# Transformer layer with latent attention, Fourier mixing and gated convolutional feed-forward

A Trainium2 kernel in Tile, and a series of changes to it. Each change is traced through the code, then its result is given.

The kernel runs a short (512) and a long (1024) sequence through normalisation, an input projection, latent attention beside Fourier mixing, an output projection and a gated feed-forward part with a convolution. Matrix operands are split into a high and a low F32R part, and mostly three products of the parts are summed in PSUM. Nearly all SBUF data sits in 51 slots of 4 KiB under the tag `pg`; PSUM has four one-bank tiles `ps` and two two-bank tiles `ps2`. The long gate/up products and `Down` use a seven-product block scheme, and the left operands of `Down` pass through the DRAM tiles `left[p]`, whose stores wait in `pending` until `flush`. Tile places the semaphores from the order of accesses in the code and gives each tile a slot at its first write.

## The inputs

The reference program's inputs, by name, type and shape:

~~~text
x_prompt: float32 [1, 1024, 1024]
x_sample: float32 [1, 512, 1024]
g_pre_mix: float32 [1, 1024]
w_in: float32 [1, 1024, 1056]
g_q: float32 [1, 256]
w_uq: float32 [1, 256, 768]
g_kv: float32 [1, 256]
w_ukv: float32 [1, 256, 1024]
w_fnet: float32 [1, 4, 128, 128]
w_out: float32 [1, 1024, 1024]
g_post_mix: float32 [1, 1024]
g_pre_ffn: float32 [1, 1024]
w_gate: float32 [1, 1024, 2816]
w_up: float32 [1, 1024, 2816]
conv_w: float32 [1, 3, 2816]
conv_b: float32 [1, 2816]
w_down: float32 [1, 2816, 1024]
g_post_ffn: float32 [1, 1024]
~~~

## The kernel

This version passes the check below. Parts that the changes do not touch are left out, as marked.

~~~python
import math
from contextlib import ExitStack
import concourse.bass as bass
import concourse.tile as tile
from concourse import mybir
from concourse.masks import make_identity
from concourse._compat import with_exitstack
F32 = mybir.dt.float32
F32R = mybir.dt.float32r
AF = mybir.ActivationFunctionType
ALU = mybir.AluOpType
AX = mybir.AxisListType
PSUM = bass.MemoryType.PSUM
DRAM = bass.MemoryType.DRAM
P = 128
D = 1024
KT = D // P
S_LONG = 1024
S_SHORT = 512
HEADS = 8
NOPE = 64
ROPE = 32
LORA = 256
GROUPS = 4
D_FF = 2816
NJ = D_FF // P
EPS = 1e-6
ORDER = (7, 0, 1, 2, 3, 4, 5, 6)
ATTN_SCALE = 1.0 / math.sqrt(NOPE + ROPE)
NPG = 51
# ... lines 31 to 42 left out
):
# ... lines 44 to 46 left out
    sb = ctx.enter_context(tc.tile_pool(name="sb", bufs=1))
    psp = ctx.enter_context(tc.tile_pool(name="psp", bufs=1, space=PSUM))
    dr = ctx.enter_context(tc.tile_pool(name="dr", bufs=1, space=DRAM))
    uid = [0]
    def nm(base):
        uid[0] += 1
        return f"{base}_{uid[0]}"
    def pg(shape, dt, base):
        return sb.tile(shape, dt, tag="pg", bufs=NPG, name=nm(base))
    def small(base, n=1, bufs=8):
        return sb.tile([P, n], F32, tag=f"sm_{base}", bufs=bufs, name=nm(base))
    def ps1(base):
        return psp.tile([P, 512], F32, tag="ps", bufs=4, name=nm(base))
    def ps2(base):
        return psp.tile([P, 1024], F32, tag="ps2", bufs=2, name=nm(base))
    def f32(ap):
        return ap.bitcast(F32)
    mm = nc.tensor.matmul
    def load(dst, src):
        nc.sync.dma_start(dst, src)
    def store(dst, src):
        nc.sync.dma_start(dst, src)
    pending = [[], []]
    def store_later(dst, src):
        pending[1].append((dst, src))
    def flush(keep=0):
        pending[0] += pending[1][:0 if keep else len(pending[1])]
        for dst, src in pending[0]:
            store(dst, src)
        pending[:] = [pending[1] if keep else [], []]
    def split(hi, lo, src, lo_eng=None):
        nc.scalar.copy(hi, src)
        (lo_eng or nc.gpsimd).tensor_tensor(out=lo, in0=src, in1=f32(hi), op=ALU.subtract)
    ident = sb.tile([P, P], F32, name="ident")
    make_identity(nc, ident)
    sel = sb.tile([P, P], F32, name="sel")
    mhalf = sb.tile([P, 2], F32, name="mhalf")
    nc.vector.memset(mhalf, -0.5)
    mone = sb.tile([P, 1], F32, name="mone")
    nc.vector.memset(mone, -1.0)
    par = sb.tile([P, P], F32, name="par")
# ... lines 88 to 98 left out
    def finish_params(col, row, rows):
        pt0 = ps1("pt0")
        nc.tensor.transpose(pt0[:, 0:row], rows[0:row, :], ident[0:row, 0:row])
        nc.vector.tensor_copy(par[:, col:col + row], pt0[:, 0:row])
    def param(key, i):
        c = first_row[key] + i
        return par[:, c:c + 1]
    def rstd(ss, n, cols=1):
        v = small("v", cols)
        nc.vector.tensor_scalar(out=v, in0=ss, scalar1=1.0 / n, scalar2=EPS, op0=ALU.mult, op1=ALU.add)
        r = small("r", cols)
        nc.gpsimd.tensor_tensor(out=r, in0=v, in1=mhalf[:, 0:cols], op=ALU.pow)
        return r
    def transposed_split(blocks, col, gcol, base):
        pt = ps1(base)
        for b in range(4):
# ... lines 115 to 119 left out
    def seq(x, y, S, tdft, name):
# ... lines 121 to 124 left out
        q.mixT = dr.tile([D, S], F32, name=f"mixT_{name}")
        q.x1 = dr.tile([S, D], F32, name=f"x1_{name}")
# ... lines 127 to 131 left out
        return q
    def load_x(q, c, blocks=range(4)):
        xs = []
        for b in blocks:
# ... lines 136 to 140 left out
    def norm_x(xs):
        for xb in xs:
            junk = pg([P, D], F32, "junk")
            ss = small("ss")
            nc.scalar.activation(junk, xb, AF.Square, accum_out=ss)
            r = rstd(ss, D)
            nc.vector.tensor_scalar(out=xb, in0=xb, scalar1=r, scalar2=None, op0=ALU.mult)
    def prep_win(w, k, raw, eng):
        hi = pg([P, 1024], F32R, "winh")
        lo = pg([P, 1024], F32R, "winl")
        split(hi, lo, raw, eng)
        w.t.append((hi, lo))
    def load_win(k):
        raw = pg([P, 1024], F32, "winr")
        load(raw[:, 0:512], w_in[k * P:(k + 1) * P, 0:512])
        load(raw[:, 512:1024], w_in[k * P:(k + 1) * P, 544:1056])
        return raw
# ... lines 158 to 174 left out
    def transpose_x1(xs, k):
        return transposed_split(xs, k * P, param("pre", k), "hT")
# ... lines 177 to 185 left out
    def pair_out(wide):
        if wide:
            t = ps2("pc")
            return t[:, 0:512], t[:, 512:1024]
        return ps1("pc"), ps1("pf")
# ... lines 191 to 219 left out
    def key_rope(q, c, w, hT, cs4):
        pk = ps1("pk")
        for k in range(KT):
            mm(pk, w.kr[:, k, :], hT[k][:, 0, :], start=(k == 0), stop=False)
            mm(pk, w.kr[:, k, :], hT[k][:, 1, :], start=False, stop=(k == KT - 1))
        km = pg([P, 512], F32, "km")
        nc.vector.tensor_tensor(out=km, in0=pk, in1=cs4[:, c * 512:(c + 1) * 512], op=ALU.mult)
        return km
    def key_rope_finish(q, c, km):
        if q.kr is None:
            q.kr = pg([P, q.S], F32, "kr")
        pk2 = ps1("pk2")
        mm(pk2, sel, km, start=True, stop=True)
        nc.scalar.copy(q.kr[:, c * 512:(c + 1) * 512], pk2)
    def transpose_c(q, c, cb):
        for t in range(4):
            q.c[t][c] = transposed_split(cb, t * P, param("q", t) if t < 2 else param("kv", t - 2), "cT")
# ... lines 237 to 251 left out
    def fourier_load(q, n):
        raw = pg([P, 2, q.tdft.shape[3]], F32, "tr")
        load(raw, q.tdft[n])
        q.traw[n] = raw
    def fourier_table(q, n, eng=None):
        w = q.tdft.shape[3]
        if 4 * w <= 1024:
            t = pg([P, 2, 2, w], F32R, "th")
            th, tl = t[:, 0], t[:, 1]
        else:
            th = pg([P, 2, w], F32R, "th")
            tl = pg([P, 2, w], F32R, "tl")
        split(th, tl, q.traw[n], eng)
        q.tab[n] = (th, tl)
    def fourier_operand(q, key):
        eh = pg([P, 2, 512], F32R, "eh")
        el = pg([P, 2, 512], F32R, "el")
        split(eh, el, q.fold[key], nc.vector)
        q.ops[key] = (eh, el)
    def fourier_fold(q):
        a, b = q.fold["s", 0], q.fold["s", 1]
        for key, op in (("e", ALU.add), ("o", ALU.subtract)):
            t = q.fold[key] = pg([P, 2, 512], F32, "ff")
            nc.gpsimd.tensor_tensor(out=t, in0=a, in1=b, op=op)
    def fourier_positions(q, g):
        H, Q = q.S // 2, q.S // 4
# ... lines 278 to 280 left out
        py = [ps1("py"), ps1("py")]
        def products(i, cols, terms, first, last):
            o = py[i][:, cols]
            for z, (key, j, n, m, tc) in enumerate(terms):
                (eh, el), (th, tl) = q.ops[key], q.tab[n]
                a = first and z == 0
                mm(o, eh[:, j, gs], th[:, m, tc], start=a, stop=False)
                mm(o, eh[:, j, gs], tl[:, m, tc], start=False, stop=False)
                mm(o, el[:, j, gs], th[:, m, tc], start=False, stop=(last and z == len(terms) - 1))
# ... lines 290 to 309 left out
    def fourier_channels(q, g, w, y):
        S, H, Q = q.S, q.S // 2, q.S // 4
# ... lines 312 to 315 left out
        def product(o, i, yhi, ylo):
            mm(o, w.hi[:, i, gs], yhi, start=True, stop=False)
            mm(o, w.hi[:, i, gs], ylo, start=False, stop=False)
            mm(o, w.lo[:, i, gs], yhi, start=False, stop=True)
# ... lines 320 to 329 left out
        def stt(o, a, b, op):
            nc.vector.scalar_tensor_tensor(out=o, in0=a, scalar=norm, in1=b, op0=ALU.mult, op1=op)
        stt(fT[:, 0:H:2], pu[:, 0:Q], vs[:, 0:Q], ALU.subtract)
        stt(fT[:, 1:H:2], pu[:, Q:H], vs[:, Q:H], ALU.subtract)
# ... lines 334 to 337 left out
    def fourier_steps(q, w):
        y = [None] * GROUPS
        def positions(g):
            y[g] = fourier_positions(q, g)
        def channels(g):
            fourier_channels(q, g, w, y[g])
        steps = [lambda: positions(0)]
        for g in range(GROUPS):
            if g + 1 < GROUPS:
                steps.append(lambda g=g: positions(g + 1))
            steps.append(lambda g=g: channels(g))
        return steps
    def load_attention(ws, w, cols):
        for kt in range(2):
            raw = pg([P, HEADS, cols], F32, "wqkvr")
            load(raw, w[kt * P:(kt + 1) * P, :].rearrange("p (h c) -> p h c", h=HEADS))
            ws.append(raw)
    def prep_attention_kv(w, wkv):
        w.q, w.k, w.v = [], [], []
        for kt in range(2):
            raw = wkv[kt]
            t = pg([P, 2, HEADS, 64], F32R, "wv")
            split(t[:, 0], t[:, 1], raw[:, :, 64:128], nc.vector)
            w.v.append(t.rearrange("p t h c -> p t (h c)"))
            t = pg([P, 2, HEADS, 64], F32R, "wk")
            for d0, s0, n in ((0, ORDER[0], 1), (1, 0, HEADS - 1)):
                split(t[:, 0, d0:d0 + n], t[:, 1, d0:d0 + n], raw[:, s0:s0 + n, 0:64])
            w.k.append(t.rearrange("p t h c -> p t (h c)"))
    def prep_attention_q(w, wq):
        for kt in range(2):
            raw = wq[kt]
            arr = pg([P, HEADS, P], F32, "wqa")
            for odd in range(2):
                src = raw[:, odd::2, :]
                dst = arr[:, odd::2, :]
                n0, r0 = (0, 64) if odd else (64, 0)
                nc.vector.tensor_copy(dst[:, :, n0:n0 + 64], src[:, :, 0:64])
                nc.vector.tensor_copy(dst[:, :, r0:r0 + 32], src[:, :, 64:96])
                nc.vector.tensor_copy(dst[:, :, r0 + 32:r0 + 48], src[:, :, 80:96])
                nc.vector.tensor_copy(dst[:, :, r0 + 48:r0 + 64], src[:, :, 64:80])
            hi = pg([P, HEADS, P], F32R, "wqh")
            lo = pg([P, HEADS, P], F32R, "wql")
            split(hi, lo, arr)
            w.q.append((hi, lo))
        w.cs = []
        for i in range(2):
            t = pg([P, S_LONG], F32, "cs")
            load(t, t_rope[i])
            w.cs.append(t)
    def attention_values(q, w, blocks=None):
        for b in blocks or range(q.KB):
            c, s = b // 4, slice((b % 4) * P, (b % 4 + 1) * P)
            pv = ps1("pv")
            for kt in range(2):
                ct = q.c[2 + kt][c]
                mm(pv, ct[:, 0, s], w.v[kt][:, 0, :], start=(kt == 0), stop=False)
                mm(pv, ct[:, 0, s], w.v[kt][:, 1, :], start=False, stop=False)
                mm(pv, ct[:, 1, s], w.v[kt][:, 0, :], start=False, stop=(kt == 1))
            t = pg([P, 4, 4, 64], F32R, "vc")
            src = pv.rearrange("p (a b c) -> p a b c", a=4, b=2)
            nc.scalar.copy(t[:, :, 0:4:3, :], src)
            nc.vector.tensor_tensor(out=t[:, :, 1:3, :], in0=src, in1=f32(t[:, :, 0:4:3, :]), op=ALU.subtract)
            q.vc[b] = t.rearrange("p a b c -> p a (b c)")
    def attention_keys(q):
        S, C = q.S, q.C
        for odd in range(2):
            rows = slice(64, P) if odd else slice(0, 64)
            if C == 1:
                t = pg([P, 2, S], F32R, "kt")
                hi, lo = t[:, 0, :], t[:, 1, :]
            else:
                hi, lo = pg([P, S], F32R, "kt"), pg([P, S], F32R, "kt")
            nc.scalar.copy(hi[rows, :], q.kr[rows, :])
            nc.vector.tensor_tensor(out=lo[rows, :], in0=q.kr[rows, :], in1=f32(hi[rows, :]), op=ALU.subtract)
            q.ks.append((hi, lo))
    def project_k(q, w, i):
        for c in range(q.C):
            pk = ps1("pk")
            s0 = i * P
            for kt in range(2):
                ct = q.c[2 + kt][c]
                mm(pk, w.k[kt][:, 0, s0:s0 + P], ct[:, 0, :], start=(kt == 0), stop=False)
                mm(pk, w.k[kt][:, 0, s0:s0 + P], ct[:, 1, :], start=False, stop=False)
                mm(pk, w.k[kt][:, 1, s0:s0 + P], ct[:, 0, :], start=False, stop=(kt == 1))
            cc = slice(c * 512, (c + 1) * 512)
            for odd in (1, 0):
                rows = slice(0, 64) if odd else slice(64, P)
                hi, lo = q.ks[odd]
                nc.scalar.copy(hi[rows, cc], pk[rows, :])
                nc.vector.tensor_tensor(out=lo[rows, cc], in0=pk[rows, :], in1=f32(hi[rows, cc]), op=ALU.subtract)
    def project_q(q, w, h):
        S = q.S
        if q.C == 1:
            t = pg([P, 2, S], F32R, "qh")
            hi, lo = t[:, 0, :], t[:, 1, :]
        else:
            hi, lo = pg([P, S], F32R, "qh"), pg([P, S], F32R, "ql")
        for c in range(q.C):
            pq = ps1("pq")
            for kt in range(2):
                ct = q.c[kt][c]
                wh, wl = w.q[kt]
                mm(pq, wh[:, h, :], ct[:, 0, :], start=(kt == 0), stop=False)
                mm(pq, wh[:, h, :], ct[:, 1, :], start=False, stop=False)
                mm(pq, wl[:, h, :], ct[:, 0, :], start=False, stop=(kt == 1))
            cc = slice(c * 512, (c + 1) * 512)
            t = pg([P, 512], F32, "qt")
            nc.vector.tensor_tensor(out=t, in0=pq, in1=w.cs[h % 2][:, cc], op=ALU.mult)
            split(hi[:, cc], lo[:, cc], t, nc.vector if q.C == 1 else None)
        q.qt[h] = (hi, lo)
    def scores(q, h, c, b, pr):
        S = q.S
        qh, ql = q.qt[h]
        kh, kl = q.ks[h % 2]
        s = slice(c * 512 + b * P, c * 512 + (b + 1) * P)
        sc = ps2("sc")
        halves = [slice(i * 512, (i + 1) * 512) for i in range(q.C)]
        for st, mv, a, z in ((qh, kh, True, False), (qh, kl, False, False), (ql, kh, False, True)):
            for hs in halves:
                mm(sc[:, hs], st[:, s], mv[:, hs], start=a, stop=z)
        mx = small("mx")
        sm = small("sm")
        nc.vector.tensor_reduce(out=mx, in_=sc[:, 0:S], op=ALU.max, axis=AX.X, negate=True)
        nc.scalar.activation(pr, sc[:, 0:S], AF.Exp, bias=mx, scale=1.0, accum_out=sm)
        rs = small("rs")
        nc.gpsimd.tensor_tensor(out=rs, in0=sm, in1=mone, op=ALU.pow)
        nc.gpsimd.tensor_tensor(out=pr, in0=pr, in1=rs.to_broadcast([P, S]), op=ALU.mult)
    def transpose_p(q, prs, kb):
        pt = ps1("pt")
        for b in range(4):
            nc.tensor.transpose(pt[:, b * P:(b + 1) * P], prs[b][:, kb * P:(kb + 1) * P], ident)
        t = pg([P, 2, 512], F32R, "pT")
# ... lines 470 to 472 left out
    def values(q, h, kb, t, pa):
        st = q.vc[kb][:, h // 2, (h % 2) * P:(h % 2 + 1) * P]
        mm(pa, st, t[:, 0, :], start=(kb == 0), stop=False)
        mm(pa, st, t[:, 1, :], start=False, stop=(kb == q.KB - 1))
    def attention_finish(q, h, c, pa):
        rows, other = (slice(64, P), slice(0, 64)) if h % 2 else (slice(0, 64), slice(64, P))
        t = pg([P, 512], F32, "at")
        nc.scalar.copy(t[rows, :], pa[other, :])
        nc.vector.tensor_tensor(out=t[rows, :], in0=pa[rows, :], in1=t[rows, :], op=ALU.add)
        store(q.mixT[h * 64:(h + 1) * 64, c * 512:(c + 1) * 512], t[rows, :])
    def attention(seqs, w, late, hooks):
        units = [(q, h, c) for q in seqs for h in ORDER for c in range(q.C)]
        LAG = 4
# ... lines 486 to 537 left out
    def load_wout(k):
        raw = pg([P, D], F32, "wor")
        load(raw, w_out[k * P:(k + 1) * P, :])
        return raw
    def prep_wout(raw, eng=None):
        hi = pg([P, D], F32R, "woh")
        lo = pg([P, D], F32R, "wol")
        split(hi, lo, raw, eng)
        return hi, lo
    def broadcast_gain(g):
        t = pg([P, D], F32, "gb")
        load(t, g.to_broadcast([P, D]))
        return t
# ... lines 551 to 565 left out
    HALVES = (slice(0, 512), slice(512, 1024))
    def out_product(b, mt, w):
# ... lines 568 to 575 left out
        return pm
    def out_finish(q, c, b, pm, gb):
        t0 = c * 512 + b * P
        xb = pg([P, D], F32, "xb")
# ... lines 580 to 591 left out
        return m
    def out_block(q, c, b, mt, w, gb):
        return out_finish(q, c, b, out_product(b, mt, w), gb)
    def transpose_h2(q, c, hb):
        for k in range(KT):
            q.h2[k][c] = transposed_split(hb, k * P, param("ffn", k), "h2T")
    def tt(eng, o, a, b, op):
        eng.tensor_tensor(out=o, in0=a, in1=b, op=op)
    def combine_left(a11, a12, a21, a22, base, eng):
        s12, s34 = pg([P, 2, 512], F32, base), pg([P, 2, 512], F32, base)
        n = a11.shape[1]
        s = [t[:, i, 0:n] for t in (s12, s34) for i in range(2)]
        tt(eng, s[0], a21, a22, ALU.add)
        tt(eng, s[1], s[0], a11, ALU.subtract)
        tt(eng, s[2], a11, a21, ALU.subtract)
        tt(eng, s[3], a12, s[1], ALU.subtract)
        return s12, s34
    def combine_right(b11, b12, b21, b22, base, eng, eng2=None):
# ... lines 610 to 614 left out
        return t12, t34
    def operand(src, base, eng):
        t = pg([P, 2, 512], F32R, base)
        split(t[:, 0, :], t[:, 1, :], src, eng)
        return t
    NPAIR = NJ // 2
    A11, A12, A22, S1, S2, S3, S4 = range(7)
    left = [dr.tile([7, P, 768], F32, name=f"left_{p}") for p in range(NPAIR)]
    def load_weight(w, j):
        raw = pg([P, KT, P], F32, "wr")
        load(raw, w[:, j * P:(j + 1) * P].rearrange("(k p) c -> p k c", p=P))
        return raw
    def convolve(g, t, j, S):
        nc.scalar.activation(t, g, AF.Identity, scale=param("w1", j), bias=param("cb", j))
        nc.vector.scalar_tensor_tensor(out=t[:, 1:S], in0=g[:, 0:S - 1], scalar=param("w0", j), in1=t[:, 1:S], op0=ALU.mult, op1=ALU.add)
        nc.vector.scalar_tensor_tensor(out=t[:, 0:S - 1], in0=g[:, 1:S], scalar=param("w2", j), in1=t[:, 0:S - 1], op0=ALU.mult, op1=ALU.add)
        nc.scalar.activation(t, t, AF.Gelu_apprx_tanh)
    class ShortGateUp:
        AHEAD = 3
        def __init__(self, q):
            self.q = q
            self.order = [(kind, j) for j in range(NJ) for kind in "gu"]
            self.done = 0
            self.ready = {}
            self.pair = None
        def prepare(self, upto):
            while self.done < min(upto, len(self.order)):
                kind, j = key = self.order[self.done]
                raw = load_weight(w_gate if kind == "g" else w_up, j)
                hi = pg([P, KT, P], F32R, "wh")
                lo = pg([P, KT, P], F32R, "wl")
                split(hi, lo, raw, nc.vector if kind == "u" else nc.gpsimd)
                self.ready[key] = (hi, lo)
                self.done += 1
        def product(self, kind, j, o):
            self.prepare(self.order.index((kind, j)) + 1 + self.AHEAD)
            hi, lo = self.ready.pop((kind, j))
            for k in range(KT):
                for st, part in ((hi, 0), (hi, 1), (lo, 0)):
                    mm(o, st[:, k, :], self.q.h2[k][0][:, part, :], start=(k == 0 and st is hi and part == 0), stop=(k == KT - 1 and st is lo))
            return o
        def unit(self, j):
            S = self.q.S
# ... lines 658 to 673 left out
    class LongGateUp:
        def __init__(self, q):
            self.q = q
            self.a = [[None] * 4 for _ in range(7)]
            self.raw, self.w = {}, {}
            self.t = None
        def left(self, kk, hb):
            a = []
            for c in range(2):
                t = pg([P, 2, 512], F32, "ha")
                for i in range(2):
                    k = kk + 4 * i
                    pt = ps1("h2T")
                    for b in range(4):
                        nc.tensor.transpose(pt[:, b * P:(b + 1) * P], hb[c][b][:, k * P:(k + 1) * P], ident)
                    if i:
                        nc.vector.tensor_scalar(out=t[:, i, :], in0=pt, scalar1=param("ffn", k), scalar2=None, op0=ALU.mult)
                    else:
                        nc.scalar.activation(t[:, i, :], pt, AF.Copy, scale=param("ffn", k))
                a.append(t)
            s12, s34 = combine_left(a[0][:, 0, :], a[0][:, 1, :], a[1][:, 0, :], a[1][:, 1, :], "hs", nc.vector)
            self.parts = ((A11, a[0][:, 0, :]), (A12, a[0][:, 1, :]), (A22, a[1][:, 1, :]),
                          (S1, s12[:, 0, :]), (S2, s12[:, 1, :]), (S3, s34[:, 0, :]), (S4, s34[:, 1, :]))
        def left_operands(self, kk, n):
            for i, src in self.parts[n]:
                self.a[i][kk] = operand(src, "hl", nc.vector if i % 2 else nc.gpsimd)
        def fetch(self, j):
            if j < NJ and j not in self.raw:
                self.raw[j] = load_weight(w_gate, j), load_weight(w_up, j)
# ... lines 703 to 717 left out
        def product(self, o, i, w, start, stop):
            for kk in range(4):
                a, s = self.a[i][kk], slice(kk * P, (kk + 1) * P)
                for wp, ap in ((0, 0), (0, 1), (1, 0)):
                    mm(o, w[:, wp, s], a[:, ap, :], start=(start and kk == 0 and wp == 0 and ap == 0), stop=(stop and kk == 3 and wp == 1), skip_group_check=True)
        def unit(self, j, down=None):
            S = self.q.S
            flush()
            if down is not None:
                down.prepare(2)
            nxt = self.weight_steps(j + 1)
            w = self.w.pop(j)
# ... lines 730 to 733 left out
            uu = pg([P, S], F32, "uu")
            self.product(x, A11, w["b11"], True, True)
            nc.scalar.copy(m1, x)
            nxt[0]()
            self.product(y, S2, w["t2"], True, True)
            tt(nc.vector, u1, y, m1, ALU.add)
            nxt[1]()
            self.product(x, A12, w["b21"], False, True)
            nc.scalar.copy(g[:, 0:512], x)
            nxt[2]()
            z = ps1("mz")
            self.product(z, S1, w["t1"], True, True)
            nxt[3]()
            self.product(y, S3, w["t3"], False, True)
            u2 = m1
            tt(nc.vector, u2, y, m1, ALU.add)
            tt(nc.vector, uu[:, 512:S], z, u2, ALU.add)
            nxt[4]()
            v = ps1("mv")
            self.product(v, A22, w["t4"], True, True)
            tt(nc.vector, g[:, 512:S], v, u2, ALU.add)
            nxt[5]()
            self.fetch(j + 2)
            if down is not None:
                down.prepare(4)
            self.product(z, S4, w["b22"], False, True)
            nxt[6]()
            if down is not None:
                down.prepare(6)
                down.fetch(8)
            t = pg([P, S], F32, "t")
            convolve(g, t, j, S)
            tt(nc.vector, uu[:, 0:512], z, u1, ALU.add)
            tt(nc.vector, t, uu, t, ALU.mult)
            if j % 2 == 0:
                self.t = t
                return
            p, t1, t2 = j // 2, self.t, t
            s = combine_left(t1[:, 0:512], t2[:, 0:512], t1[:, 512:S], t2[:, 512:S], "sa", nc.vector)
            o = left[p].rearrange("i p c -> p i c")[:, :, 0:512]
            store_later(o[:, A11, :], t1[:, 0:512])
            store_later(o[:, A12:A22 + 1, :], t2.rearrange("p (i c) -> p i c", i=2))
            store_later(o[:, S1:S2 + 1, :], s[0])
            store_later(o[:, S3:S4 + 1, :], s[1])
    class Down:
        AHEAD = 9
        ORDER = (
            (S1, "t1", True), (S2, "t2", True), (A22, "t4", True), (A11, (0, 0), True), (A12, (1, 0), False), (S3, "t3", True), (S4, (1, 1), True),
        )
        def __init__(self, short, long):
            self.rows = [(long, b * P, 512 + b * P) for b in range(4)] + [(short, b * P, 256 + b * P) for b in range(2)]
            self.keys = [(n, p) for n in range(7) for p in range(NPAIR)]
            self.done = self.fetched = 0
            self.raw, self.ready, self.comb = {}, {}, {}
        def fetch(self, upto):
            while self.fetched < min(upto, len(self.keys)):
                n, p = key = self.keys[self.fetched]
                i, what, _ = self.ORDER[n]
                if p % 2 == 0:
                    self.raw["aw", n, p] = self.left(i, range(p, min(p + 2, NPAIR)), slice(0, 512), "raw")
                if p % 4 == 0:
                    self.raw["an", n, p] = self.left(i, range(p, min(p + 4, NPAIR)), slice(512, 768), "ran")
                rows = w_down[2 * p * P:(2 * p + 2) * P, :].rearrange("(i p) c -> p i c", p=P)
                if what == "t1":
                    t = pg([P, 2, 512], F32, "rb")
                    load(t, rows[:, 0, :].rearrange("p (h c) -> p h c", h=2))
                elif what == "t3":
                    t = pg([P, 2, 512], F32, "rb")
                    load(t, rows[:, :, 512:1024])
                else:
                    j, h = what if not isinstance(what, str) else (1, 1 if what == "t2" else 0)
                    t = pg([P, 512], F32, "rb")
                    load(t, rows[:, j, h * 512:(h + 1) * 512])
                self.raw["b", n, p] = t
                self.fetched += 1
        def left(self, i, ps, cols, base):
            ra = pg([P, len(ps), cols.stop - cols.start], F32, base)
            for z, p in enumerate(ps):
                load(ra[:, z, :], left[p][i, :, cols])
            return ra
        def both(self, ra, base):
            hi, lo = (pg(list(ra.shape), F32R, base) for _ in range(2))
            split(hi, lo, ra, nc.vector)
            return hi, lo
        def right(self, n, p, what):
            rb = self.raw.pop(("b", n, p))
            if not isinstance(what, str):
                return rb
            if what == "t3":
                tt(nc.vector, rb[:, 1, :], rb[:, 1, :], rb[:, 0, :], ALU.subtract)
                return rb[:, 1, :]
            if what == "t1" and p % 2 == 0:
                self.comb[p // 2] = pg([P, 2, 512], F32, "tc")
            t = self.comb[p // 2][:, p % 2, :]
            if what == "t1":
                tt(nc.vector, t, rb[:, 1, :], rb[:, 0, :], ALU.subtract)
            else:
                tt(nc.vector, t, rb, t, ALU.subtract)
            return t
        def prepare(self, upto):
            self.fetch(upto)
            while self.done < min(upto, len(self.keys)):
                n, p = self.keys[self.done]
                if p % 2 == 0:
                    self.wide = self.both(self.raw.pop(("aw", n, p)), "aw")
                if p % 4 == 0:
                    self.narrow = self.both(self.raw.pop(("an", n, p)), "an")
                w = operand(self.right(n, p, self.ORDER[n][1]), "bw", nc.gpsimd)
                self.ready[n, p] = ([t[:, p % 2, :] for t in self.wide], [t[:, p % 4, :] for t in self.narrow], w)
                self.done += 1
        def products(self, o, b, ops, start, stop):
            wide, narrow, w = ops
            (ah, al), s = (wide, b) if b < 4 else (narrow, b - 4)
            s = slice(s * P, (s + 1) * P)
            for st, wp in ((ah, 0), (ah, 1), (al, 0)):
                mm(o, st[:, s], w[:, wp, :], start=(start and st is ah and wp == 0), stop=(stop and st is al), skip_group_check=True)
        def banks(self):
            wide = ps2("po2")
            return [ps1("po") for _ in range(4)] + [wide[:, 0:512], wide[:, 512:1024]]
        def halves(self, base):
            t = [pg([P, 2, 512], F32, base) for _ in range(3)]
            return [t[b // 2][:, b % 2, :] for b in range(6)]
        def run(self):
            self.junk = pg([P, D], F32, "junk")
            last = 6
            blocks = (4, 5, 0, 1, 2, 3)
            for n in range(last):
                if self.ORDER[n][2]:
                    bk = self.banks()
                for p in range(NPAIR):
                    at = n * NPAIR + p
                    self.fetch(at + 3 + self.AHEAD if at else NPAIR - 1)
                    self.prepare(at + 1 + min(self.AHEAD, 6 + 2 * at))
                    ops = self.ready.pop((n, p))
                    for b in range(6):
                        self.products(bk[b], b, ops, self.ORDER[n][2] and p == 0, p == NPAIR - 1)
                    flush()
                    if n == 5 and p % 2 == 0:
                        self.start_first(c11[p // 2], ss[p // 2])
                if n == 0:
                    m5 = self.halves("m5")
                    for b in range(6):
                        nc.scalar.copy(m5[b], bk[b])
                elif n == 1:
                    u1 = self.halves("u1")
                    for b in range(6):
                        nc.scalar.copy(u1[b], bk[b])
                elif n == 2:
                    m4 = self.halves("m4")
                    for b in range(6):
                        nc.scalar.copy(m4[b], bk[b])
                elif n == 3:
                    for b in range(6):
                        tt(nc.vector, u1[b], bk[b], u1[b], ALU.add)
                    for b in range(6):
                        for m in (m4, m5):
                            tt(nc.gpsimd, m[b], u1[b], m[b], ALU.add)
                elif n == 4:
                    self.gb = broadcast_gain(g_post_ffn)
                    c11, ss = self.halves("c11"), [small("ssd", 2) for _ in range(6)]
                    for b in range(6):
                        nc.scalar.copy(c11[b], bk[b])
                elif n == 5:
                    c2 = {}
                    for b in blocks:
                        c2[b] = pg([P, 2, 512], F32, "c2")
                        for i, m in enumerate((m4, m5)):
                            tt(nc.vector, c2[b][:, i, :], bk[b], m[b], ALU.add)
            self.prepare(len(self.keys))
            bk = self.banks()
            flush()
            xb = self.residual(blocks[0], 1)
            for i, b in enumerate(blocks):
                nxt = self.residual(blocks[i + 1], 1) if i < 5 else None
                for p in range(NPAIR):
                    self.products(bk[b], b, self.ready[last, p], p == 0, p == NPAIR - 1)
                    if p == 5:
                        self.finish_second(b, c2[b])
                self.finish_first(b, bk[b], m5[b], c11[b], ss[b], xb)
                xb = nxt
        def residual(self, b, i):
            q, t0 = self.rows[b][0], self.rows[b][i]
            xb = pg([P, D], F32, "x1")
            load(xb, q.x1[t0:t0 + P, :])
            return xb
        def finish_second(self, b, c):
            q, _, t0 = self.rows[b]
            c = c.rearrange("p i c -> p (i c)")
            xb = self.residual(b, 2)
            ss = small("ss")
            nc.scalar.activation(self.junk, c, AF.Square, accum_out=ss)
            tt(nc.gpsimd, c, c, self.gb, ALU.mult)
            r = rstd(ss, D)
            nc.vector.scalar_tensor_tensor(out=xb, in0=c, scalar=r, in1=xb, op0=ALU.mult, op1=ALU.add)
            store(q.y[t0:t0 + P, :], xb)
        def start_first(self, c, ss):
            nc.scalar.activation(self.junk[:, 0:512], c, AF.Square, accum_out=ss[:, 0:1])
            tt(nc.gpsimd, c, c, self.gb[:, 0:512], ALU.mult)
        def finish_first(self, b, po, u, c11, ss, xb):
            q, t0, _ = self.rows[b]
            c = pg([P, 512], F32, "c12")
            tt(nc.vector, c, po, u, ALU.add)
            nc.scalar.activation(self.junk[:, 0:512], c, AF.Square, accum_out=ss[:, 1:2])
            sa = small("ss")
            tt(nc.vector, sa, ss[:, 0:1], ss[:, 1:2], ALU.add)
            tt(nc.vector if b == 3 else nc.gpsimd, c, c, self.gb[:, 512:1024], ALU.mult)
            r = rstd(sa, D)
            for h, hs in ((c11, HALVES[0]), (c, HALVES[1])):
                nc.vector.scalar_tensor_tensor(out=xb[:, hs], in0=h, scalar=r, in1=xb[:, hs], op0=ALU.mult, op1=ALU.add)
                store(q.y[t0:t0 + P, hs], xb[:, hs])
    short = seq(x_sample, y_sample, S_SHORT, t_dft_s, "s")
    long = seq(x_prompt, y_prompt, S_LONG, t_dft_l, "l")
    chunks = [(short, 0), (long, 0), (long, 1)]
    win = Ctx()
    win.t = []
    xs, raws = [], []
    for b in range(4):
        xs += load_x(*chunks[0], (b,))
        if b == 0:
            pre = load_params(0, [(("pre",), g_pre_mix[0], KT)])
        raws.append(load_win(b))
    raws += [load_win(k) for k in range(4, KT)]
    hT = [pg([P, 2, 512], F32R, "hT") for _ in range(KT)]
    first = [pair_out(True), pair_out(True)]
    norm_x(xs[0:1])
    finish_params(*pre)
# ... lines 960 to 965 left out
    in_products(win, hT, (0,), first[0:1], (1,))
    prep_win(win, 2, raws[2], nc.gpsimd)
    for k in range(2):
        transpose_blocks(xs, k, (1,), hT[k])
        in_products(win, hT, (1,), first[1:2], (k,))
    for k in range(2, KT):
        transpose_blocks(xs, k, (0, 1), hT[k])
        if k + 1 < KT:
            prep_win(win, k + 1, raws[k + 1], nc.gpsimd if k % 2 else nc.vector)
        in_products(win, hT, (0, 1), first, (k,))
        if k in (2, 3):
# ... lines 977 to 980 left out
    prep_win_kr(win)
    load(sel, t_sel)
    rest = load_params(KT, [
        (("ffn",), g_pre_ffn[0], KT), (("q",), g_q[0], 2), (("kv",), g_kv[0], 2),
        (("w0", "w1", "w2"), conv_w.rearrange("i f -> (i f)"), 3 * NJ), (("cb",), conv_b[0], NJ),
    ])
    cs4 = pg([P, S_LONG], F32, "cs4")
    load(cs4, t_rope[2])
    prev = None
    fs = []
    def between0():
        wf.append(prep_fourier())
        for n in range(2):
            fourier_load(short, n)
            fourier_table(short, n, nc.vector if n % 2 else nc.gpsimd)
        for key in "sd":
            fourier_operand(short, (key, 0))
        fs.extend(fourier_steps(short, wf[0]))
    def between1():
        for f in fs[:3]:
            f()
    def between2():
        for f in fs[3:7]:
            f()
        load_attention(wkvr, w_ukv, NOPE + 64)
        for n in (0, 2):
            fourier_load(long, n)
    def between3():
        fourier_fold(long)
        fs[7]()
    wf, wkvr, wqr = [], [], []
    between = [between0, between1, between2, between3]
    for i, (q, c) in enumerate(chunks):
        if i + 1 < len(chunks):
            xs = load_x(*chunks[i + 1])
        cb = Blocks()
        blocks = [0, 1, 2, 3]
        if i == 0:
            for b, o in enumerate(first):
                in_finish(q, c, b, o, cb)
            blocks = [2, 3]
        for b in blocks:
            o = pair_out(not (i == 0 and b == 2))
            in_products(win, hT, (b,), (o,))
            if b == 3 and i + 1 < len(chunks):
                nxt = [transpose_x1(xs, k) for k in range(2)]
            in_finish(q, c, b, o, cb)
            if b == 0 and i == 1:
                finish_params(*rest)
            if b == 0 and prev is not None:
                key_rope_finish(prev[0], prev[1], prev[3])
                transpose_c(*prev[:3])
            if b == 2 and i + 1 < len(chunks):
                norm_x(xs)
            if i == 2:
                between[b]()
        cur = hT
        if i + 1 < len(chunks):
            hT = nxt + [transpose_x1(xs, k) for k in range(2, KT)]
        else:
            transpose_c(q, c, cb)
        km = key_rope(q, c, win, cur, cs4)
        prev = (q, c, cb, km)
    fourier_load(long, 1)
    load_attention(wqr, w_uq, NOPE + ROPE)
    wa = Ctx()
    prep_attention_kv(wa, wkvr)
    fourier_table(long, 0)
    fourier_operand(long, ("d", 0))
    fourier_table(long, 2)
    for key in "eo":
        fourier_operand(long, key)
    attention_values(short, wa)
    key_rope_finish(prev[0], prev[1], prev[3])
    fourier_table(long, 1)
    fourier_operand(long, ("d", 1))
    for i, f in enumerate(fourier_steps(long, wf[0])):
        f()
        if i == 1:
            prep_attention_q(wa, wqr)
            attention_keys(short)
    project_k(short, wa, 0)
    project_q(short, wa, ORDER[0])
    gb1 = broadcast_gain(g_post_mix)
    wo = []
    hooks = {}
    def at(unit, f):
        hooks.setdefault(unit, []).append(f)
    box = {}
    raws = {}
    def wload(k):
        raws[k] = load_wout(k)
    def wsplit(k):
        wo.append(prep_wout(raws[k], nc.vector if k % 2 else nc.gpsimd))
    for k, load_at, split_at in (
        (0, (5, 0, 0), (5, 1, 2)), (1, (5, 1, 0), (6, 0, 2)), (2, (6, 1, 2), (7, 0, 0)), (3, (6, 1, 2), (7, 0, 1)),
        (4, (6, 1, 3), (7, 0, 2)), (5, (7, 0, 0), (7, 0, 3)), (6, (7, 0, 1), (7, 1, 0)), (7, (7, 0, 2), (7, 1, 1)),
    ):
        at(("l", *load_at), lambda k=k: wload(k))
        at(("l", *split_at), lambda k=k: wsplit(k))
    for b in range(8):
        at(("s", b // 2, 0, b % 2 * 2), lambda b=b: attention_values(long, wa, (b,)))
    at(("l", 7, 1, 0), lambda: box.update(mr=mix_load(short, 0), mt=[]))
    at(("l", 7, 1, 3), lambda: box["mt"].extend(mix_operands(box["mr"][0:2])))
    gu_short, gu_long = ShortGateUp(short), LongGateUp(long)
    def mix_short():
        mt = box["mt"]
        mt += mix_operands(box["mr"][2:4])
        hb = box["hb"] = []
        for b in range(3):
            hb.append(out_block(short, 0, b, mt, wo, gb1))
            if b == 1:
                gu_short.prepare(2)
        return lambda: hb.append(out_block(short, 0, 3, mt, wo, gb1))
    attention((short, long), wa, mix_short, hooks)
    short.h2 = [[None] for _ in range(KT)]
    transpose_h2(short, 0, box["hb"])
# ... lines 1098 to 1100 left out
    steps[2] = [lambda: box.update(mt=mix_operands(box["mr"]))]
    def blocks(c, bs):
        for b in bs:
            hb[c].append(out_block(long, c, b, box["mt"], wo, gb1))
    def last_block():
        raws = mix_load(long, 1)
        pm = out_product(3, box["mt"], wo)
        box["mt"] = mix_operands(raws)
        hb[0].append(out_finish(long, 0, 3, pm, gb1))
# ... lines 1110 to 1127 left out
def _tables():
# ... lines 1129 to 1146 left out
    for S in (S_LONG, S_SHORT):
        H, Q = S // 2, S // 4
# ... lines 1149 to 1162 left out
_INS = ['x_prompt', 'x_sample', 'g_pre_mix', 'w_in', 'g_q', 'w_uq', 'g_kv', 'w_ukv', 'w_fnet', 'w_out',
        'g_post_mix', 'g_pre_ffn', 'w_gate', 'w_up', 'conv_w', 'conv_b', 'w_down', 'g_post_ffn']
_TABLES = ['t_rope', 't_sel', 't_dft', 't_dft_l', 't_dft_s']
_OUTS = [((1, S_LONG, D), 'float32'), ((1, S_SHORT, D), 'float32')]
def kernel(**inputs):
# ... lines 1168 to 1175 left out
    for name, a in feeds:
        arrays[f"in_{name}_dram"] = a
        args.append(nc.dram_tensor(f"in_{name}_dram", a.shape, _mybir.dt.from_np(a.dtype), kind="ExternalInput").ap())
    for i, (shape, dtype) in enumerate(_OUTS):
        dt = _mybir.dt.from_np(_np.dtype(dtype))
        args.append(nc.dram_tensor(f"out_{i}_dram", shape, dt, kind="ExternalOutput").ap())
# ... lines 1182 to 1186 left out
~~~

## The check

Each version is built for the chip and then run in the instruction-level simulator with its race detector on. The run must end, and the outputs must be finite and agree with the reference within bounds. A version can fail by a data race (a PSUM bank conflict among them), a semaphore race, a deadlock, NaN or inf, wrong values, a read of memory that it has not written, or a refusal by the build. The simulator fills memory that was never written with NaN and refuses most reads of bytes that still belong to an earlier tile. Tile gives a tile its slot at its first write; tiles of one tag take their slots in the order in which the code first writes them, while other ready work may be reordered; a deadlock over slots is found when the kernel is built.

## Change 1, to the kernel above

This one passes the check and is taken as given; some later changes start from it.

~~~diff
--- before.py
+++ after.py
@@ -352,6 +352,15 @@
             raw = pg([P, HEADS, cols], F32, "wqkvr")
             load(raw, w[kt * P:(kt + 1) * P, :].rearrange("p (h c) -> p h c", h=HEADS))
             ws.append(raw)
+    def load_attention_q(ws):
+        for kt in range(2):
+            arr = pg([P, HEADS, P], F32, "wqa")
+            src = w_uq[kt * P:(kt + 1) * P, :].rearrange("p (h c) -> p h c", h=HEADS)
+            for odd in range(2):
+                n0, r0 = (0, 64) if odd else (64, 0)
+                for to, of, n in ((n0, 0, 64), (r0, 64, 32), (r0 + 32, 80, 16), (r0 + 48, 64, 16)):
+                    load(arr[:, odd::2, to:to + n], src[:, odd::2, of:of + n])
+            ws.append(arr)
     def prep_attention_kv(w, wkv):
         w.q, w.k, w.v = [], [], []
         for kt in range(2):
@@ -365,19 +374,9 @@
             w.k.append(t.rearrange("p t h c -> p t (h c)"))
     def prep_attention_q(w, wq):
         for kt in range(2):
-            raw = wq[kt]
-            arr = pg([P, HEADS, P], F32, "wqa")
-            for odd in range(2):
-                src = raw[:, odd::2, :]
-                dst = arr[:, odd::2, :]
-                n0, r0 = (0, 64) if odd else (64, 0)
-                nc.vector.tensor_copy(dst[:, :, n0:n0 + 64], src[:, :, 0:64])
-                nc.vector.tensor_copy(dst[:, :, r0:r0 + 32], src[:, :, 64:96])
-                nc.vector.tensor_copy(dst[:, :, r0 + 32:r0 + 48], src[:, :, 80:96])
-                nc.vector.tensor_copy(dst[:, :, r0 + 48:r0 + 64], src[:, :, 64:80])
             hi = pg([P, HEADS, P], F32R, "wqh")
             lo = pg([P, HEADS, P], F32R, "wql")
-            split(hi, lo, arr)
+            split(hi, lo, wq[kt])
             w.q.append((hi, lo))
         w.cs = []
         for i in range(2):
@@ -770,13 +769,17 @@
                 return
             p, t1, t2 = j // 2, self.t, t
             s = combine_left(t1[:, 0:512], t2[:, 0:512], t1[:, 512:S], t2[:, 512:S], "sa", nc.vector)
+            if down is not None:
+                down.raw["aw", 0, p] = s[0][:, 0:1, :]
             o = left[p].rearrange("i p c -> p i c")[:, :, 0:512]
-            store_later(o[:, A11, :], t1[:, 0:512])
-            store_later(o[:, A12:A22 + 1, :], t2.rearrange("p (i c) -> p i c", i=2))
-            store_later(o[:, S1:S2 + 1, :], s[0])
-            store_later(o[:, S3:S4 + 1, :], s[1])
+            put = store_later if down is None else nc.scalar.dma_start
+            put(o[:, A11, :], t1[:, 0:512])
+            put(o[:, A12:A22 + 1, :], t2.rearrange("p (i c) -> p i c", i=2))
+            put(o[:, S1:S2 + 1, :], s[0])
+            put(o[:, S3:S4 + 1, :], s[1])
     class Down:
         AHEAD = 9
+        BLOCKS = (4, 5, 0, 1, 2, 3)
         ORDER = (
             (S1, "t1", True), (S2, "t2", True), (A22, "t4", True), (A11, (0, 0), True), (A12, (1, 0), False), (S3, "t3", True), (S4, (1, 1), True),
         )
@@ -789,7 +792,7 @@
             while self.fetched < min(upto, len(self.keys)):
                 n, p = key = self.keys[self.fetched]
                 i, what, _ = self.ORDER[n]
-                if p % 2 == 0:
+                if p % 2 == 0 and ("aw", n, p) not in self.raw:
                     self.raw["aw", n, p] = self.left(i, range(p, min(p + 2, NPAIR)), slice(0, 512), "raw")
                 if p % 4 == 0:
                     self.raw["an", n, p] = self.left(i, range(p, min(p + 4, NPAIR)), slice(512, 768), "ran")
@@ -856,13 +859,13 @@
         def run(self):
             self.junk = pg([P, D], F32, "junk")
             last = 6
-            blocks = (4, 5, 0, 1, 2, 3)
+            blocks = self.BLOCKS
             for n in range(last):
                 if self.ORDER[n][2]:
                     bk = self.banks()
                 for p in range(NPAIR):
                     at = n * NPAIR + p
-                    self.fetch(at + 3 + self.AHEAD if at else NPAIR - 1)
+                    self.fetch(at + 3 + self.AHEAD)
                     self.prepare(at + 1 + min(self.AHEAD, 6 + 2 * at))
                     ops = self.ready.pop((n, p))
                     for b in range(6):
@@ -907,8 +910,9 @@
                 nxt = self.residual(blocks[i + 1], 1) if i < 5 else None
                 for p in range(NPAIR):
                     self.products(bk[b], b, self.ready[last, p], p == 0, p == NPAIR - 1)
-                    if p == 5:
-                        self.finish_second(b, c2[b])
+                    if i < 3 and p in (2, 7):
+                        k = blocks[2 * i + p // 7]
+                        self.finish_second(k, c2[k])
                 self.finish_first(b, bk[b], m5[b], c11[b], ss[b], xb)
                 xb = nxt
         def residual(self, b, i):
@@ -936,8 +940,8 @@
             nc.scalar.activation(self.junk[:, 0:512], c, AF.Square, accum_out=ss[:, 1:2])
             sa = small("ss")
             tt(nc.vector, sa, ss[:, 0:1], ss[:, 1:2], ALU.add)
-            tt(nc.vector if b == 3 else nc.gpsimd, c, c, self.gb[:, 512:1024], ALU.mult)
             r = rstd(sa, D)
+            tt(nc.vector if b in self.BLOCKS[-2:] else nc.gpsimd, c, c, self.gb[:, 512:1024], ALU.mult)
             for h, hs in ((c11, HALVES[0]), (c, HALVES[1])):
                 nc.vector.scalar_tensor_tensor(out=xb[:, hs], in0=h, scalar=r, in1=xb[:, hs], op0=ALU.mult, op1=ALU.add)
                 store(q.y[t0:t0 + P, hs], xb[:, hs])
@@ -1002,13 +1006,14 @@
     def between2():
         for f in fs[3:7]:
             f()
-        load_attention(wkvr, w_ukv, NOPE + 64)
         for n in (0, 2):
             fourier_load(long, n)
+        load_attention_q(wqr)
     def between3():
         fourier_fold(long)
         fs[7]()
     wf, wkvr, wqr = [], [], []
+    wa = Ctx()
     between = [between0, between1, between2, between3]
     for i, (q, c) in enumerate(chunks):
         if i + 1 < len(chunks):
@@ -1030,8 +1035,14 @@
             if b == 0 and prev is not None:
                 key_rope_finish(prev[0], prev[1], prev[3])
                 transpose_c(*prev[:3])
+                if i == 1:
+                    attention_keys(short)
             if b == 2 and i + 1 < len(chunks):
                 norm_x(xs)
+            if i == 1 and b == 0:
+                load_attention(wkvr, w_ukv, NOPE + 64)
+            if i == 1 and b == 1:
+                prep_attention_kv(wa, wkvr)
             if i == 2:
                 between[b]()
         cur = hT
~~~

## Change 2, on top of change 1

This one passes the check and is taken as given; a later change starts from it.

~~~diff
--- before.py
+++ after.py
@@ -352,15 +352,6 @@
             raw = pg([P, HEADS, cols], F32, "wqkvr")
             load(raw, w[kt * P:(kt + 1) * P, :].rearrange("p (h c) -> p h c", h=HEADS))
             ws.append(raw)
-    def load_attention_q(ws):
-        for kt in range(2):
-            arr = pg([P, HEADS, P], F32, "wqa")
-            src = w_uq[kt * P:(kt + 1) * P, :].rearrange("p (h c) -> p h c", h=HEADS)
-            for odd in range(2):
-                n0, r0 = (0, 64) if odd else (64, 0)
-                for to, of, n in ((n0, 0, 64), (r0, 64, 32), (r0 + 32, 80, 16), (r0 + 48, 64, 16)):
-                    load(arr[:, odd::2, to:to + n], src[:, odd::2, of:of + n])
-            ws.append(arr)
     def prep_attention_kv(w, wkv):
         w.q, w.k, w.v = [], [], []
         for kt in range(2):
@@ -374,9 +365,19 @@
             w.k.append(t.rearrange("p t h c -> p t (h c)"))
     def prep_attention_q(w, wq):
         for kt in range(2):
+            raw = wq[kt]
+            arr = pg([P, HEADS, P], F32, "wqa")
+            for odd in range(2):
+                src = raw[:, odd::2, :]
+                dst = arr[:, odd::2, :]
+                n0, r0 = (0, 64) if odd else (64, 0)
+                nc.vector.tensor_copy(dst[:, :, n0:n0 + 64], src[:, :, 0:64])
+                nc.vector.tensor_copy(dst[:, :, r0:r0 + 32], src[:, :, 64:96])
+                nc.vector.tensor_copy(dst[:, :, r0 + 32:r0 + 48], src[:, :, 80:96])
+                nc.vector.tensor_copy(dst[:, :, r0 + 48:r0 + 64], src[:, :, 64:80])
             hi = pg([P, HEADS, P], F32R, "wqh")
             lo = pg([P, HEADS, P], F32R, "wql")
-            split(hi, lo, wq[kt])
+            split(hi, lo, arr)
             w.q.append((hi, lo))
         w.cs = []
         for i in range(2):
@@ -940,8 +941,8 @@
             nc.scalar.activation(self.junk[:, 0:512], c, AF.Square, accum_out=ss[:, 1:2])
             sa = small("ss")
             tt(nc.vector, sa, ss[:, 0:1], ss[:, 1:2], ALU.add)
+            tt(nc.vector if b in self.BLOCKS[-2:] else nc.gpsimd, c, c, self.gb[:, 512:1024], ALU.mult)
             r = rstd(sa, D)
-            tt(nc.vector if b in self.BLOCKS[-2:] else nc.gpsimd, c, c, self.gb[:, 512:1024], ALU.mult)
             for h, hs in ((c11, HALVES[0]), (c, HALVES[1])):
                 nc.vector.scalar_tensor_tensor(out=xb[:, hs], in0=h, scalar=r, in1=xb[:, hs], op0=ALU.mult, op1=ALU.add)
                 store(q.y[t0:t0 + P, hs], xb[:, hs])
@@ -1001,15 +1002,17 @@
             fourier_operand(short, (key, 0))
         fs.extend(fourier_steps(short, wf[0]))
     def between1():
+        load_attention(wkvr, w_ukv, NOPE + 64)
         for f in fs[:3]:
             f()
     def between2():
         for f in fs[3:7]:
             f()
+        load_attention(wkvr, w_ukv, NOPE + 64)
         for n in (0, 2):
             fourier_load(long, n)
-        load_attention_q(wqr)
     def between3():
+        prep_attention_kv(wa, wkvr)
         fourier_fold(long)
         fs[7]()
     wf, wkvr, wqr = [], [], []
@@ -1035,14 +1038,8 @@
             if b == 0 and prev is not None:
                 key_rope_finish(prev[0], prev[1], prev[3])
                 transpose_c(*prev[:3])
-                if i == 1:
-                    attention_keys(short)
             if b == 2 and i + 1 < len(chunks):
                 norm_x(xs)
-            if i == 1 and b == 0:
-                load_attention(wkvr, w_ukv, NOPE + 64)
-            if i == 1 and b == 1:
-                prep_attention_kv(wa, wkvr)
             if i == 2:
                 between[b]()
         cur = hT
@@ -1054,8 +1051,6 @@
         prev = (q, c, cb, km)
     fourier_load(long, 1)
     load_attention(wqr, w_uq, NOPE + ROPE)
-    wa = Ctx()
-    prep_attention_kv(wa, wkvr)
     fourier_table(long, 0)
     fourier_operand(long, ("d", 0))
     fourier_table(long, 2)
~~~

## Change 3, to the kernel above

~~~diff
--- before.py
+++ after.py
@@ -776,9 +776,10 @@
             store_later(o[:, S1:S2 + 1, :], s[0])
             store_later(o[:, S3:S4 + 1, :], s[1])
     class Down:
-        AHEAD = 9
+        AHEAD = 5
+        TAIL = 5
         ORDER = (
-            (S1, "t1", True), (S2, "t2", True), (A22, "t4", True), (A11, (0, 0), True), (A12, (1, 0), False), (S3, "t3", True), (S4, (1, 1), True),
+            (A11, (0, 0), True), (A12, (1, 0), False), (S1, "t1", True), (S2, "t2", True), (S4, (1, 1), True), (S3, "t3", True), (A22, "t4", True),
         )
         def __init__(self, short, long):
             self.rows = [(long, b * P, 512 + b * P) for b in range(4)] + [(short, b * P, 256 + b * P) for b in range(2)]
~~~

The change reorders the seven products in `Down.ORDER`, lowers `AHEAD` from 9 to 5, and adds a constant `TAIL`. Two things are to be checked: whether each `n` branch of `run`, and the final `finish_first`, combines the product that now stands at that position, and whether the `self.comb` tiles still pass from `t1` through `t2` to `t4` in that sequence.

The branches of `run` are tied to the position `n`, and the diff leaves them alone. At `n == 0` the banks now hold A11·B11, which is copied to `m5`. Position 1 is `(A12, (1, 0), False)`, so it accumulates onto the same banks, and `u1` becomes A11·B11 + A12·B21. Position 2 puts S1·t1 into `m4`. At `n == 3`, S2·t2 is added to `u1`, and `u1` to `m4` and `m5`. Position 4, `(S4, (1, 1), True)`, opens new banks, and `nc.scalar.copy(c11[b], bk[b])` stores S4·B22.

`finish_first` scales `c11` and adds it into columns 0 to 511, where A11·B11 + A12·B21 belongs. For the other columns it adds A22·t4 to `m5`, where S4·B22 belongs.

`self.comb` is filled by `t1` at position 2 and updated by `t2` at 3 and `t4` at 6. `prepare` walks the keys in that order, so the right operands stay correct. Correct products are combined in the wrong roles, and both outputs get wrong values.

Verdict: it gives wrong values.

Result: the version gave wrong values.

~~~text
output 0 (1, 1024, 1024): relative error 1.271e+00 (under 2e-2 is asked for); farthest at (0, 376, 459): -50.61573028564453 for 63.93815612792969
output 1 (1, 512, 1024): relative error 1.272e+00 (under 2e-2 is asked for); farthest at (0, 17, 612): 64.81963348388672 for -50.130027770996094
~~~

## Change 4, to the kernel above

~~~diff
--- before.py
+++ after.py
@@ -759,7 +759,6 @@
             self.product(z, S4, w["b22"], False, True)
             nxt[6]()
             if down is not None:
-                down.prepare(6)
                 down.fetch(8)
             t = pg([P, S], F32, "t")
             convolve(g, t, j, S)
~~~

The change removes `down.prepare(6)` from `LongGateUp.unit`, leaving `down.fetch(8)` as the next call on `down` after `down.prepare(4)`, so later operands are split in `Down.run`. Two things are to be checked: whether the `pg` slots taken by the fetched but unsplit tiles can be freed for the first writes that follow, and whether every `self.ready` entry exists when `run` pops it.

After `prepare(4)`, `down.fetch(8)` leaves seven raw tiles for keys 4 to 7: four `rb`, two `raw` and one `ran`. In the kernel above ten tiles stood there: for keys 4 and 5 two `bw`, two `aw`, two `an` and one `tc`, and for keys 6 and 7 two `rb` and one `raw`. Later first writes in the unit meet three fewer held slots.

In `run`, `self.fetch(... NPAIR - 1)` adds four raw tiles for keys 8 and 9, making 11. Splitting key 4 adds six tiles and releases three; key 5 adds one and releases one. That ends at 14, which equals the former ten plus four, and no step between exceeds it. The slots suffice as they did.

`prepare` walks the keys from `self.done`, now 4. Key 4 has `p % 4 == 0`, so `self.wide` and `self.narrow` are made afresh there. At `at = 0` the call reaches `1 + min(9, 6)` = 7 keys, and later calls always reach past `at`. Every `self.ready.pop((n, p))` finds its entry.

Verdict: it passes the check.

Result: the version passed the check.

## Change 5, on top of change 1

This one passes the check and is taken as given; a later change starts from it.

~~~diff
--- before.py
+++ after.py
@@ -1053,9 +1053,6 @@
         km = key_rope(q, c, win, cur, cs4)
         prev = (q, c, cb, km)
     fourier_load(long, 1)
-    load_attention(wqr, w_uq, NOPE + ROPE)
-    wa = Ctx()
-    prep_attention_kv(wa, wkvr)
     fourier_table(long, 0)
     fourier_operand(long, ("d", 0))
     fourier_table(long, 2)
@@ -1069,7 +1066,6 @@
         f()
         if i == 1:
             prep_attention_q(wa, wqr)
-            attention_keys(short)
     project_k(short, wa, 0)
     project_q(short, wa, ORDER[0])
     gb1 = broadcast_gain(g_post_mix)
~~~

## Change 6, to the kernel above

~~~diff
--- before.py
+++ after.py
@@ -861,9 +861,8 @@
                 if self.ORDER[n][2]:
                     bk = self.banks()
                 for p in range(NPAIR):
-                    at = n * NPAIR + p
-                    self.fetch(at + 3 + self.AHEAD if at else NPAIR - 1)
-                    self.prepare(at + 1 + min(self.AHEAD, 6 + 2 * at))
+                    self.fetch(n * NPAIR + p + 3 + self.AHEAD)
+                    self.prepare(n * NPAIR + p + 1 + min(self.AHEAD, 4 + 2 * (n * NPAIR + p)))
                     ops = self.ready.pop((n, p))
                     for b in range(6):
                         self.products(bk[b], b, ops, self.ORDER[n][2] and p == 0, p == NPAIR - 1)
~~~

The change drops the special case for the first step in `Down.run`, so `fetch` always reaches `AHEAD + 3` keys ahead, and starts `prepare` slightly less far ahead. Two things are to be checked: whether every `left[p]` region that the first `fetch` loads has been stored, given the stores that wait for `flush`, and whether the extra raw tiles fit in the `pg` slots.

At the first step the new line evaluates to `self.fetch(0 + 3 + 9)`, so keys 0 to 11 are loaded. Key 10 is `n = 0`, `p = 10`. There `p % 2 == 0`, and `self.left(S1, range(10, 11), slice(0, 512), "raw")` loads `left[10][3, :, 0:512]`.

Those bytes come from the last unit, `j = 21`, which ends by queueing them with `store_later(o[:, S1:S2 + 1, :], s[0])`. The `flush()` of that unit stands at its top, ahead of the queueing. The next printed `flush()` stands in `run`, below the products of the first step. Tile orders accesses as the code writes them, so the load precedes the store and reads 128 × 512 elements that nothing has written. The simulator fills such memory with NaN.

The slots are not the obstacle. Six ready keys hold 19, the raw tiles of keys 6 to 11 hold 12 and the four tiles awaiting stores four: 35 of 51. The NaN of pair 10 is what the first step brings in.

Verdict: it produces NaN or inf.

Result: the version produced NaN or inf.

~~~text
NonfiniteError: left_10_84 has 65536 nan elements, 100%
~~~

## Change 7, on top of change 2

~~~diff
--- before.py
+++ after.py
@@ -454,7 +454,12 @@
         halves = [slice(i * 512, (i + 1) * 512) for i in range(q.C)]
         for st, mv, a, z in ((qh, kh, True, False), (qh, kl, False, False), (ql, kh, False, True)):
             for hs in halves:
-                mm(sc[:, hs], st[:, s], mv[:, hs], start=a, stop=z)
+                if z:
+                    for g in range(2):
+                        rr = slice(32 * g + (64 if hs.start else 0), 32 * g + 32 + (64 if hs.start else 0))
+                        mm(sc[:, hs], st[rr, s], mv[rr, hs], start=a, stop=z)
+                else:
+                    mm(sc[:, hs], st[:, s], mv[:, hs], start=a, stop=z)
         mx = small("mx")
         sm = small("sm")
         nc.vector.tensor_reduce(out=mx, in_=sc[:, 0:S], op=ALU.max, axis=AX.X, negate=True)
@@ -1002,7 +1007,6 @@
             fourier_operand(short, (key, 0))
         fs.extend(fourier_steps(short, wf[0]))
     def between1():
-        load_attention(wkvr, w_ukv, NOPE + 64)
         for f in fs[:3]:
             f()
     def between2():
@@ -1012,11 +1016,9 @@
         for n in (0, 2):
             fourier_load(long, n)
     def between3():
-        prep_attention_kv(wa, wkvr)
         fourier_fold(long)
         fs[7]()
     wf, wkvr, wqr = [], [], []
-    wa = Ctx()
     between = [between0, between1, between2, between3]
     for i, (q, c) in enumerate(chunks):
         if i + 1 < len(chunks):
@@ -1051,6 +1053,8 @@
         prev = (q, c, cb, km)
     fourier_load(long, 1)
     load_attention(wqr, w_uq, NOPE + ROPE)
+    wa = Ctx()
+    prep_attention_kv(wa, wkvr)
     fourier_table(long, 0)
     fourier_operand(long, ("d", 0))
     fourier_table(long, 2)
~~~

The change splits the last product of `scores` into two 32-row matmuls per half, with rows chosen by `hs.start`, and moves the `wa` setup back after the chunk loop. Two things are to be checked: whether the slices `rr` cover every row that the `ql` by `kh` product must sum for each half, and whether both `stop=z` matmuls accumulate correctly in one `sc` bank.

`ql` and `kh` have 128 rows. For `hs.start` 0, `rr` is rows 0 to 31 and then 32 to 63; for 512 it is 64 to 95 and then 96 to 127. Each half therefore sums 64 of the 128 rows of the low-order product. That is a fault in the values, but values are compared only after the run.

`sc` is a `ps2` tile, and each half of 512 fp32 is one 2 KiB bank. The matmul of `g = 0` has its stationary rows at partition 0, that of `g = 1` at partition 32, so they are different row tiles of the array. Both write all 128 partitions of the same bank, 512 columns, back to back on PE with no wait between them.

The Trainium skill's page "PSUM — Partial Sum Buffer" states that TensorE writes from different row tiles of one tiling mode into one bank and quadrant collide, and that the hardware does not arbitrate. The first `scores` call, on `short` with its single half, already issues such a pair, so the race is met first.

Verdict: it fails with a data race.

Result: the version failed with a data race.

~~~text
PsumBankConflict: PSUM bank conflict (core 0): PE WRITE(sc_389_1998) and the earlier PE WRITE(sc_389_1998) both use PSUM bank 2, partitions 0-31, and nothing orders them: the earlier instruction is PE instruction #1040 and engine PE is only synchronized with PE instructions through #1027. PSUM collision: two Tensor Engine matmuls from different row tiles (stationary operands at SBUF partitions 0 and 32, tiling mode 32x128) write the same PSUM bank quadrant (partitions 0-127 and 0-127) without ordering. The PE array runs different row tiles of one tiling mode concurrently; on trn2 this is NRT error 1004 (PSUM_COLLISION) at 4 or more fp32 columns per matmul and silently wrong sums at 1-2 columns. Order the two with a semaphore wait, or put them on different banks. (neuron-cc's scheduler fences such pairs, in a pass concourse does not run; Tile serializes the accesses to each PSUM bank.)
[cut]
~~~

## Change 8, on top of change 5

~~~diff
--- before.py
+++ after.py
@@ -374,9 +374,19 @@
             w.k.append(t.rearrange("p t h c -> p t (h c)"))
     def prep_attention_q(w, wq):
         for kt in range(2):
+            raw = wq[kt]
+            arr = pg([P, HEADS, P], F32, "wqa")
+            for odd in range(2):
+                src = raw[:, odd::2, :]
+                dst = arr[:, odd::2, :]
+                n0, r0 = (0, 64) if odd else (64, 0)
+                nc.vector.tensor_copy(dst[:, :, n0:n0 + 64], src[:, :, 0:64])
+                nc.vector.tensor_copy(dst[:, :, r0:r0 + 32], src[:, :, 64:96])
+                nc.vector.tensor_copy(dst[:, :, r0 + 32:r0 + 48], src[:, :, 80:96])
+                nc.vector.tensor_copy(dst[:, :, r0 + 48:r0 + 64], src[:, :, 64:80])
             hi = pg([P, HEADS, P], F32R, "wqh")
             lo = pg([P, HEADS, P], F32R, "wql")
-            split(hi, lo, wq[kt])
+            split(hi, lo, arr)
             w.q.append((hi, lo))
         w.cs = []
         for i in range(2):
~~~

The change makes `prep_attention_q` copy each `wq[kt]` into a new `wqa` tile with the plain and rope columns inside each head rearranged, then split that tile. Two things are to be checked: whether the tiles that `wqr` holds have the column layout these copies assume, and whether the added `wqa` tiles get `pg` slots without waiting on tiles whose readers come later.

`wqr` holds only the two tiles of `load_attention_q`, which are already rearranged. For even heads (`n0, r0 = (64, 0)`) their columns 0 to 63 hold rope weights and columns 64 to 127 the 64 plain ones. The new copies assume the raw layout, with plain weights in 0 to 63 and rope in 64 to 95.

For even heads `dst[:, :, n0:n0 + 64]` receives `src[:, :, 0:64]`, so rope weights land in columns 64 to 127. `dst[:, :, r0:r0 + 32]` receives columns 64 to 95, which are plain weights, and plain weights 32 to 63 are lost. Odd heads have `n0, r0 = (0, 64)`; there each copy reads the column it writes or an equal one, and nothing changes.

Each `wqa` tile is written by eight copies and last read by the `split` of the same trip, so no later reader holds it. In `scores`, the four even heads pair rope queries with the plain rows of `q.ks[0]` and plain queries with its rope rows. Their attention is wrong, and it reaches both outputs.

Verdict: it gives wrong values.

Result: the version gave wrong values.

~~~text
output 0 (1, 1024, 1024): relative error 1.114e+00 (under 2e-2 is asked for); farthest at (0, 221, 542): -43.123199462890625 for 60.74428176879883
output 1 (1, 512, 1024): relative error 1.111e+00 (under 2e-2 is asked for); farthest at (0, 46, 636): -18.063579559326172 for 80.6209945678711
~~~

## Change 9, to the kernel above

~~~diff
--- before.py
+++ after.py
@@ -862,8 +862,7 @@
                     bk = self.banks()
                 for p in range(NPAIR):
                     at = n * NPAIR + p
-                    self.fetch(at + 3 + self.AHEAD if at else NPAIR - 1)
-                    self.prepare(at + 1 + min(self.AHEAD, 6 + 2 * at))
+                    self.prepare(at + 1 + (self.AHEAD if n < last - 1 else max(self.AHEAD, p)))
                     ops = self.ready.pop((n, p))
                     for b in range(6):
                         self.products(bk[b], b, ops, self.ORDER[n][2] and p == 0, p == NPAIR - 1)
~~~

The change removes the separate `fetch` from `Down.run` and lets `prepare` load and split operands `AHEAD` keys ahead from the first step, with a longer reach in step `n == 5`. Two things are to be checked: whether the `pg` slots can hold the larger set of prepared operands beside the tiles still awaiting readers, and whether every `left[p]` load follows the `flush` that stores its data.

`prepare(upto)` calls `self.fetch(upto)`, so raw tiles no longer run ahead of the splits. Ten ready keys take ten `bw`, at most six pairs of `aw` and four pairs of `an`: 30 slots, plus, after the first step, at most three raw tiles, or four at `n == 5`, `p = 10`. At the first step ten keys, five `tc` and the four tiles awaiting stores end at 35. At `n == 1`, three `m5` and six `tc` make 42. At `n == 5`, `p = 10` reaches one key further; with `junk`, `m5`, `m4`, `self.gb` and `c11` (11 slots) that is at most 31 + 4 + 11 = 46. At the end the 11 last keys take 29, `junk`, `m5`, `self.gb`, `c11` and `c2` take 14, and three `x1` and one `c12` make 47. All stay under 51.

At `at = 0` the call is `prepare(10)`, which reaches keys 0 to 9. `left[9]` was queued by unit 19 and stored by the `flush()` at the top of unit 20. Columns 0 to 511 of `left[10]`, queued in unit 21, are first loaded for key 10. That happens in `prepare(11)` at `at = 1`, behind the `flush()` of step 0.

Verdict: it passes the check.

Result: the version passed the check.
